# A change to a kernel

A Trainium2 kernel in raw Bass. Each change is traced through the code before it is run; then its result is given, and at the end why.

## The inputs

From the reference program:

~~~python
D_MODEL = 1024
BATCH = 1
SEQ = 128
DEPTH = 2
DEC_BATCH = 1
DEC_SEQ = 256
PAST_LEN = 128
GRID_W = 64
HEAD_DIM = 64
FOURIER_CH = D_MODEL // 4
FOURIER_GROUPS = 4
FOURIER_GW = FOURIER_CH // FOURIER_GROUPS
NA_DIM = D_MODEL - FOURIER_CH
NA_HEADS = NA_DIM // HEAD_DIM
NA_MAX_ROWS = 8
NA_COLS = 16
EVEN_IN = FOURIER_CH + 3 * NA_DIM
POOL_WINDOWS = (2, 4, 8, 16)
POOL_CH = D_MODEL // 4
POOL_GW = POOL_CH // len(POOL_WINDOWS)
RWKV_DIM = D_MODEL - POOL_CH
RWKV_HEADS = RWKV_DIM // HEAD_DIM
DECAY_LORA = 64
ICLR_LORA = 64
GATE_LORA = 128
RWKV_IN = 3 * RWKV_DIM + 2 * DECAY_LORA + 2 * ICLR_LORA + GATE_LORA
ODD_IN = POOL_CH + RWKV_IN
RW_SPLITS = (RWKV_DIM, 2 * RWKV_DIM, 3 * RWKV_DIM, 3 * RWKV_DIM + DECAY_LORA, 3 * RWKV_DIM + 2 * DECAY_LORA,
             3 * RWKV_DIM + 2 * DECAY_LORA + ICLR_LORA, 3 * RWKV_DIM + 2 * DECAY_LORA + 2 * ICLR_LORA)
D_FF = 2816
N_EXPERTS = 8
TOP_K = 2
D_FF_EXPERT = 1408
N_EVEN = (DEPTH + 1) // 2
N_ODD = DEPTH // 2
~~~

The reference program's inputs, by name, type and shape:

~~~text
x_prompt: float32 [1, 128, 1024]
x_sample: float32 [1, 256, 1024]
cache_na_k: float32 [1, 1, 128, 12, 64]
cache_na_v: float32 [1, 1, 128, 12, 64]
state_wkv: float32 [1, 1, 2, 12, 64, 64]
c: float32 [1, 1024]
c_ctx: float32 [1024]
mod_w: float32 [2, 1024, 6144]
mod_b: float32 [2, 6144]
norm_mix: float32 [2, 1024]
norm_ffn: float32 [2, 1024]
norm_final: float32 [1024]
na_w_in: float32 [1, 1024, 2560]
fourier_w: float32 [1, 4, 64, 64]
na_rel_bias: float32 [1, 12, 15, 31]
na_w_out: float32 [1, 1024, 1024]
ffn_w_gate: float32 [1, 1024, 2816]
ffn_w_up: float32 [1, 1024, 2816]
ffn_w_down: float32 [1, 2816, 1024]
rw_w_in: float32 [1, 1024, 2944]
pool_w: float32 [1, 4, 64, 64]
pool_scale: float32 [1, 256]
shift_mu: float32 [1, 2, 2688]
decay_w0: float32 [1, 2, 768]
decay_up: float32 [1, 2, 64, 768]
iclr_a0: float32 [1, 2, 768]
iclr_up: float32 [1, 2, 64, 768]
gate_up: float32 [1, 128, 768]
k_k: float32 [1, 768]
k_a: float32 [1, 768]
r_k: float32 [1, 12, 64]
gn_w: float32 [1, 768]
gn_b: float32 [1, 768]
rw_w_out: float32 [1, 1024, 1024]
router_w: float32 [1, 1024, 8]
router_b: float32 [1, 8]
moe_w_gate: float32 [1, 8, 1024, 1408]
moe_w_up: float32 [1, 8, 1024, 1408]
moe_w_down: float32 [1, 8, 1408, 1024]
~~~

## The kernel

This version passes the check below. Parts that the changes do not touch are left out, as marked.

~~~python
import math
from contextlib import ExitStack
import concourse.bass as bass
from concourse import mybir
F32 = mybir.dt.float32
F32R = mybir.dt.float32r
I32 = mybir.dt.int32
ALU = mybir.AluOpType
ACT = mybir.ActivationFunctionType
AX = mybir.AxisListType
P = 128
D = 1024
KT = D // P
SEQ, DEC = 128, 256
TOK = SEQ + DEC
TT = TOK // P
BANK = 512
HD = 64
PAIRS = 6
# ... lines 20 to 28 left out
C = 64
NCH = TOK // C
RMS_EPS, GN_EPS, L2_EPS = 1e-6, 64e-5, 1e-12
DECAY = math.exp(-0.5)
LEVELS = (2, 4, 8, 16, 32)
# ... lines 34 to 45 left out
def steps(names):
    names = list(names)
    place = {name: i for i, name in enumerate(names)}
    assert len(place) == len(names)
    given = []
    def inc(name):
        assert place[name] == len(given) % len(names), name
        given.append(name)
        return 1
    def at(name, j=0):
        return j * len(names) + place[name] + 1
    return inc, at
class Core:
    def __init__(self, nc, I, O):
        self.nc, self.I, self.O = nc, I, O
# ... lines 61 to 71 left out
        R.PS = whole.enter_context(nc.psum_tensor("banks", [P, 8, BANK], F32))
        R.B = [R.PS[:, i, :] for i in range(8)]
# ... lines 74 to 179 left out
def modulation(R, ahead, spread):
    nc = R.nc
    stack, sb = local(R)
    with stack:
# ... lines 184 to 190 left out
        squares, mean, root, rstd, scaled, x_turned = (R.early_sem(f"norm0_{n}") for n in ("squares", "mean", "root", "rstd", "scaled", "turned"))
# ... lines 192 to 322 left out
def fourier(R, ahead):
    nc = R.nc
    stack, sb = local(R)
    with stack:
# ... lines 327 to 331 left out
        w_in, tables, gw, zero = R.f_w_in, R.f_tables_in, R.early_sem("fw_group"), R.early_sem("fw_zero")
        pe_done = R.early_sem("fourier_pe_done")
        pe_inc, pe_at = steps([f"{w}{m}" for w in ("in", "chan", "spec", "out") for m in range(2)])
        act_done = R.early_sem("fourier_act_done")
        act_inc, act_at = steps([f"{w}{m}" for w in ("in", "chan", "spec", "out") for m in range(2)])
# ... lines 337 to 410 left out
def attention(R, ahead):
    nc = R.nc
    stack, sb = local(R)
    with stack:
# ... lines 415 to 421 left out
        S = sb("scores", [P, 2, TOK])
# ... lines 423 to 429 left out
        LAST = PAIRS - 1
        pairs = range(PAIRS)
# ... lines 432 to 441 left out
        pe_done = R.early_sem("attn_pe_done")
        pe_inc, pe_at = steps(["ck.0", "kp.0", "s0.0"] + [x for j in pairs for x in pe_turn(j)])
        def act_turn(j):
            for t in range(TT):
                yield f"exp{t}.{j}"
                if t == 0 and j:
                    yield f"out.{j - 1}"
                if t and j < LAST:
                    yield f"{'qk'[t - 1]}.{j + 1}"
                yield f"pt{t}.{j}"
        act_done = R.early_sem("attn_act_done")
        act_inc, act_at = steps(["q.0", "k.0"] + [x for j in pairs for x in act_turn(j)] + [f"out.{LAST}"])
# ... lines 454 to 461 left out
        dve_done = R.early_sem("attn_dve_done")
        dve_inc, dve_at = steps(["ck.0", "kp.0"] + [x for j in pairs for x in dve_turn(j)])
# ... lines 464 to 477 left out
        with nc.Block() as block:
# ... lines 479 to 689 left out
            def _(dve):
# ... lines 691 to 748 left out
                shift, scale = (R.B[7][:, i * 2 * KT:(i + 1) * 2 * KT].rearrange("p (k c) -> p k c", c=2) for i in range(2))
# ... lines 750 to 769 left out
def mixed_normed(R, ahead):
    nc = R.nc
    stack, sb = local(R)
    with stack:
# ... lines 774 to 781 left out
        done, gated = R.sem("mixed_done0"), R.sem("mixed_gated0")
# ... lines 783 to 788 left out
        with nc.Block() as block:
# ... lines 790 to 848 left out
            def _(dve):
# ... lines 850 to 855 left out
                def gate(u):
# ... lines 857 to 870 left out
                def rstd(a, b, n):
# ... lines 872 to 874 left out
                def scale(t):
# ... lines 876 to 902 left out
def dense_ffn(R):
    nc = R.nc
    stack, sb = local(R)
    with stack:
# ... lines 907 to 918 left out
        squares, mean, root, rstd = R.sem("norm2_squares"), R.sem("norm2_mean"), R.sem("norm2_root"), R.sem("norm2_rstd")
# ... lines 920 to 931 left out
        done, gated, added = R.sem("down_done"), R.sem("ffn_was_gated"), R.sem("ffn_was_added")
# ... lines 933 to 941 left out
        with nc.Block() as block:
# ... lines 943 to 985 left out
            def _(pe):
# ... lines 987 to 1002 left out
                def down(f):
# ... lines 1004 to 1006 left out
                    for u in range(6):
# ... lines 1008 to 1010 left out
                        if f == NF - 1:
                            mm.then_inc(done, 1)
# ... lines 1013 to 1043 left out
                for i, (col, c, _, _) in enumerate(gates):
                    if i == 7:
                        pe.wait_ge(gate_even, 1)
                    nc.tensor.matmul(R.B[gate_bank[i]][:, :], ones[:, :], A[:, c, col:col + BANK], start=True, stop=True).then_inc(summed, sums_inc(f"gate{i}"))
            @block.scalar
            def _(act):
# ... lines 1050 to 1085 left out
                nc.scalar.activation(rt[:, :], ms[:, :], ACT.Sqrt).then_inc(root, 1)
                act.wait_ge(rstd, 1)
                for t in (0, 2):
                    nc.scalar.activation(XN[:, t, :], R.X[:, t, :], ACT.Copy, scale=rs[:, t:t + 1]).then_inc(scaled, 1)
# ... lines 1090 to 1096 left out
                for i in range(0, 8, 2):
                    _, c, to, h = gates[i]
                    act.wait_ge(summed, sums_at(f"gate{i}"))
                    nc.scalar.activation(to[:, c, h * BANK:(h + 1) * BANK], R.B[gate_bank[i]][:, :], ACT.Copy).then_inc(gate_even, 1)
            @block.vector
            def _(dve):
# ... lines 1103 to 1139 left out
                for u in range(6):
                    t, h = divmod(u, 2)
                    dve.wait_ge(done, u + 1)
# ... lines 1143 to 1146 left out
                def columns(n):
                    dve.wait_ge(summed, sums_at(("mixer", "ffn")[n]))
                    shift, scale = (R.B[6][:, i * 2 * KT:(i + 1) * 2 * KT].rearrange("p (k c) -> p k c", c=2) for i in range(2))
# ... lines 1150 to 1154 left out
                dve.wait_ge(root, 1)
                nc.vector.reciprocal(rs[:, :], rt[:, :]).then_inc(rstd, 1)
                dve.wait_ge(rstd, 1)
# ... lines 1158 to 1167 left out
                for i in range(1, 8, 2):
                    _, c, to, h = gates[i]
                    dve.wait_ge(summed, sums_at(f"gate{i}"))
# ... lines 1171 to 1210 left out
def front_loads(R, sp):
    W = R.front[:, :].rearrange("p (k n) -> p k n", k=KT)
# ... lines 1213 to 1217 left out
def pool_lora(R, ahead):
    nc = R.nc
    stack, sb = local(R)
    with stack:
        W = R.front[:, :].rearrange("p (k n) -> p k n", k=KT)
# ... lines 1223 to 1235 left out
        pe_done = R.sem("pl_pe_done")
        pe_inc, pe_at = steps(["rows"] + [f"m{n}" for n in range(5)] + ["pool0", "pool1"])
        act_done = R.sem("pl_act_done")
        act_inc, act_at = steps(["rows"] + [f"m{n}" for n in range(5)])
        dve_done = R.sem("pl_dve_done")
        dve_inc, dve_at = steps(["zero", "self", "params", "s2", "s4", "s8", "s16", "mean", "dif"] + [f"{x}{n}" for n in (2, 3, 4) for x in ("mid", "prev", "z")])
        with nc.Block() as block:
            @block.sync
            def _(sp):
                sp.dma_start(inv[:, :, :], const(R, "inv_count").rearrange("p (a n) -> p a n", a=2)).then_inc(t_in, 16)
                sp.wait_ge(dve_done, dve_at("zero"))
# ... lines 1247 to 1269 left out
            def _(act):
# ... lines 1271 to 1288 left out
                act.wait_ge(dve_done, dve_at("zero"))
# ... lines 1290 to 1302 left out
            def _(dve):
# ... lines 1304 to 1321 left out
                nc.vector.memset(xs[0][:, :, :], 0.0).then_inc(dve_done, dve_inc("zero"))
# ... lines 1323 to 1367 left out
HALVES = (slice(0, 64), slice(64, 128))
# ... lines 1369 to 1397 left out
def rwkv(R):
    nc = R.nc
    stack, sb = local(R)
    with stack:
        W, up, s0, masks, merge, halves, chunk = (R.rkv_w, R.lora_up, R.state_in, R.score_masks, R.merge_masks, R.same_head,
# ... lines 1403 to 1412 left out
        lw, a = sb("log_decay", [P, 2, TOK]), sb("in_rate", [P, 2, TOK])
        L, D0, D1, LB = sb("log_sum", [P, 2, TOK]), sb("before_own", [P, 2, TOK]), sb("after_own", [P, 2, TOK]), sb("log_sum_back", [P, TOK])
        E3, E4 = (sb(n, [P, 2, TOK]) for n in ("growth", "decay_after"))
        kkr, sq, kk = (sb(n, [P, TOK]) for n in ("kk_raw", "kk_sq", "kk"))
        rn, rn2 = sb("kk_norm", [P, 2 * TT]), sb("out_norm", [P, 2 * TT])
        by_head, by_head2 = sb("kk_norm_by_head", [P, TOK]), sb("out_norm_by_head", [P, TOK])
        km, nka = sb("k_mod", [P, 2, TOK]), sb("neg_kk_a", [P, 2, TOK])
        be, kt = sb("beta", [P, 2, TOK]), sb("k_grown", [P, 2, TOK])
        Kc, Bc, rk = L, lw, D0
        gates, bonuses = sb("out_gate", [P, 3, TOK]), sb("bonus", [P, 2, TOK])
        E12s, ETs = sb("decay_before_and_to", [P, 2, 2, 2, TOK]), sb("chunk_decay", [P, 2, 2, NCH])
        TM = sb("token_major", [P, TT, 7, P])
        SQ = sb("scores_T", [P, TT, 4, 4, C])
        AT, Q1, BT, Q2 = (SQ[:, :, m] for m in range(4))
        T, TI, XM = in_front(TT, 4, C), in_front(TT, 4, C), sb("masked", [P, TT, 4, C])
        BV, U, MX = sb("B_v", [P, TT, 4, HD]), sb("corrected_v", [P, TT, 2, 2, HD]), sb("keys_mixed", [P, TT, 2, P])
        NN = T
        ST = sb("states", [P, 2, SLOTS, HD])
        OSs, so, y = sb("scan_out", [P, 2, TOK]), sb("state_out", [HD, 2, P]), mid
        B = R.B
        w_in, wv_in, up_in, s_in, c_in, stored = R.rk_w_in, R.v_w_in, R.lora_up_in, R.state_in_loaded, R.scan_consts_in, R.sem("state_stored")
        NL = len(LEVELS)
        LAST = PAIRS - 1
        projected, raw_ready = R.sem("rkv_projected"), R.sem("rkv_raw_ready")
        (proj_inc, proj_at), (raw_inc, raw_at) = steps("rkv"), steps("rkv")
        tiles = range(TT)
        pairs = range(PAIRS)
        def named(words, j):
            return [f"{w}.{j}" for w in words]
        def pe_turn(j):
            more = j < LAST
            yield from named([f"t0_{t}" for t in tiles] + [f"tm{t}{i}" for t in tiles for i in "ab"] + ["bonus"], j)
# ... lines 1445 to 1459 stand in the diff
                yield from named([f"{x}{s}_{n}" for x in "us" for n in range(4) if (s, n) in CHAIN_STEPS], j)
            yield from named(["vu", "out"], j)
            if more:
                yield from named(["p0", "p1"], j + 1)
            yield f"mean.{j}"
            if more:
                yield from named(["p2", "s0"], j + 1)
            yield from named(["states", "var"], j)
        pe_done = R.sem("scan_pe_done")
        pe_inc, pe_at = steps(named(["dec0", "dec1", "rate0", "rate1", "gate", "norm", "s0", "spread", "p0", "p1", "p2"], 0)
                              + [x for j in pairs for x in pe_turn(j)] + [f"spread2.{LAST}"])
        def act_turn(j):
            more = j < LAST
            yield from named([f"t0_{t}" for t in tiles] + [f"tm{t}{i}" for t in tiles for i in "ab"], j)
            if more:
                yield from named(["th0", "th1", "lw"], j + 1)
            for l in range(NL - 1):
# ... lines 1477 to 1492 stand in the diff
            if more:
                yield from named(["z0", "z1", "z", "kkr", "sq"], j + 1)
            yield f"bonus.{j}"
            for l in range(NL):
                for x in ("xm", "up"):
                    yield from named([f"{x}{l}_{t}" for t in tiles], j)
                    if more:
                        yield from named({(1, "xm"): ["L"], (2, "xm"): ["D"], (2, "up"): ["LB", "rn"], (4, "up"): ["kk", "km", "nka"]}.get((l, x), []), j + 1)
                    if j and (l, x) == (2, "up"):
                        yield f"rstd.{j - 1}"
# ... lines 1503 to 1509 left out
            if j:
                yield from named(["yb", "y"], j - 1)
            yield f"os.{j}"
            if more:
                yield from named(MASKED[0:3], j + 1)
            yield from named(["d", "dd"], j)
            if more:
                yield from named(MASKED[3:], j + 1)
            yield f"var.{j}"
        dve_done = R.sem("scan_dve_done")
        dve_inc, dve_at = steps(["ready"] + named(["z0", "z1", "z", "kkr", "sq", "zv0", "zv1", "zv", "L", "D", "LB", "rn", "kk", "km", "nka", "ops"]
# ... lines 1521 to 1527 stand in the diff
        two = lambda ap: ap.unsqueeze(1).broadcast_to([P, 2, TOK])
        raw_bank = lambda m, j: ((6, 7, 0), (3, 4, 5))[j][m] if j < 2 else (6, 7, 3)[m]
        lora_bank = lambda n, j: {"dec0": 3, "dec1": 4, "rate0": 5, "rate1": 2, "gate": 1, "norm": 6}[n] if j == 0 else \
            {"dec0": 6, "dec1": 7, "rate0": 6, "rate1": 7, "gate": 6, "norm": 7}[n]
        mix_banks, vu_banks = (3, 6), (4, 5)
        u_bank, state_bank = (lambda n: 0 if n < 2 else 4), (lambda n: 2 + n)
# ... lines 1534 to 1539 stand in the diff
            def _(sp):
                for j in range(1, PAIRS):
                    for m in range(3):
                        if m == 2 and j >= 3:
                            sp.wait_ge(pe_done, pe_at(f"states.{j - 3}"))
                            state_load(R, sp, j - 1)
                        sp.wait_ge(projected, proj_at("rkv"[m], j - 1))
                        rkv_load(R, sp, j, m)
                    if j == 1:
                        sp.wait_ge(pe_done, pe_at("s0.0"))
                        lora_up_load(R, sp, 1)
                        state_load(R, sp, 1)
                    else:
                        sp.wait_ge(pe_done, pe_at(f"gate.{j - 1}"))
                        lora_up_load(R, sp, j)
                sp.wait_ge(pe_done, pe_at(f"states.{LAST - 2}"))
                state_load(R, sp, LAST)
                sp.wait_ge(projected, proj_at("v", LAST))
# ... lines 1558 to 1563 stand in the diff
                    nc.gpsimd.tensor_tensor(Kc[:, :, :], km[:, :, :], E4[:, :, :], ALU.mult)
                    nc.gpsimd.tensor_tensor(Bc[:, :, :], nka[:, :, :], E4[:, :, :], ALU.mult).then_inc(pool_done, pool_inc(f"ops.{j}"))
                    nc.gpsimd.tensor_scalar(rk[:, 0, :], z[:, 0, :], of("r_k", j), None, ALU.mult).then_inc(pool_done, pool_inc(f"rk0.{j}"))
                    pool.wait_ge(pool_done, pool_at(f"rk0.{j}"))
                    nc.gpsimd.tensor_tensor(rk[:, 0, :], rk[:, 0, :], z[:, 1, :], ALU.mult).then_inc(pool_done, pool_inc(f"rk.{j}"))
                def store(j):
                    pool.wait_ge(act_done, act_at(f"states.{j}"))
# ... lines 1571 to 1581 stand in the diff
                def project(m, j, ks=range(KT)):
                    if ks[0] == 0:
                        pe.wait_ge(*((w_in, 32 * j + 32) if m < 2 else (wv_in, 16 * j + 16)))
                    for k in ks:
                        mm = nc.tensor.matmul(B[raw_bank(m, j)][:, 0:TOK], W[:, m, k, :], R.HT[:, k, :], start=(k == 0), stop=(k == KT - 1))
                    if ks[-1] == KT - 1:
                        mm.then_inc(projected, proj_inc("rkv"[m]))
                def lora(name, j):
                    m, d = (0, int(name[3])) if name[:3] == "dec" else (1, int(name[4])) if name[:4] == "rate" else (2, None)
                    h = slice(0, P) if d is None else HALVES[d]
                    nc.tensor.matmul(B[lora_bank(name, j)][:, 0:TOK], up[h, m, :], R.lora[h, m, :], start=True, stop=True)\
                        .then_inc(pe_done, pe_inc(f"{name}.{j}"))
                def norm(j):
                    pe.wait_ge(dve_done, dve_at(f"sq.{j}"))
                    head_sums(B[lora_bank("norm", j)]).then_inc(pe_done, pe_inc(f"norm.{j}"))
                def head_sums(bank):
                    for t in tiles:
                        mm = nc.tensor.matmul(bank[:, 2 * t:2 * t + 2], sq[:, t * P:(t + 1) * P], halves[:, 0:P:HD], start=True, stop=True)
                    return mm
                def spread(bank, by_token):
                    for t in tiles:
# ... lines 1603 to 1612 stand in the diff
                    for d in range(2):
                        mm = nc.tensor.transpose(first_bank(j)[:, d * HD:(d + 1) * HD], s0[:, d, :, :].rearrange("v h k -> v (h k)"), R.ident[0:HD, 0:HD])
                    return mm
                def scores(t, j):
                    E12 = E12s[:, j % 2]
                    for x, left in enumerate((be, kt)):
                        for d in range(2):
                            for cp in range(2):
                                cols = slice((2 * t + cp) * C, (2 * t + cp + 1) * C)
                                for h in range(2):
                                    out = B[score_banks[t][h]].rearrange("p (m d n) -> p m d n", m=4, d=2)
                                    mm = nc.tensor.matmul(out[HALVES[cp], 2 * x:2 * x + 2, d, :], left[HALVES[h], d, cols], E12[HALVES[h], :, d, cols],
                                                          start=True, stop=True)
                    mm.then_inc(pe_done, pe_inc(f"p{t}.{j}"))
                def turned_tokens(j):
                    ka = E12s[:, j % 2, 0]
                    pe.wait_ge(pool_done, pool_at(f"ops.{j}"))
# ... lines 1630 to 1681 left out
                def levels(j):
                    more = j < LAST
                    for l in range(NL):
                        for t in tiles:
# ... lines 1686 to 1688 left out
                            else:
                                mm = to_heads(lambda cp, q: AT[HALVES[cp], t, q, :], lambda cp, q: T[HALVES[cp], t, q, :], t)
                            mm.then_inc(pe_done, pe_inc(f"x{l}_{t}.{j}"))
                        if more and l == 0:
                            pe.wait_ge(up_in, 48 * j + 96)
                            pe.wait_ge(dve_done, dve_at(f"bonus.{j}"))
                            lora("dec0", j + 1)
                            pe.wait_ge(act_done, act_at(f"tm2b.{j}"))
                            lora("dec1", j + 1)
                        if more and l == 1:
                            pe.wait_ge(act_done, act_at(f"rate0.{j + 1}"))
# ... lines 1700 to 1705 stand in the diff
                                pe.wait_ge(act_done, act_at(f"tm{(1, 0, 2)[t]}{'bba'[t]}.{j}"))
                            if l == 0:
                                mm = blocks_times(B[3 + t], TI[:, t], XM[:, t])
                            elif l < NL - 1:
                                mm = to_chunks(TI[:, t], XM[:, t], t)
                            else:
                                mm = to_chunks(XM[:, t], TI[:, t], t, kept=TI[:, t])
                            mm.then_inc(pe_done, pe_inc(f"w{l}_{t}.{j}"))
                        if more and l == 0:
                            pe.wait_ge(act_done, act_at(f"th0.{j + 1}"))
# ... lines 1716 to 1736 stand in the diff
                                for cp in range(2):
                                    mm = nc.tensor.matmul(B[mix_banks[cp]][HALVES[h], at], TM[HALVES[cp], t, d, HALVES[h]], TI[HALVES[cp], t, 2 * d + h, :],
# ... lines 1739 to 1745 stand in the diff
                    for s in range(4):
                        now = [n for n in range(4) if (s, n) in CHAIN_STEPS]
                        if s == 2 and j:
                            pe.wait_ge(dve_done, dve_at(f"s1_3.{j}"))
                            out_norms(j - 1)
                        for n in now:
                            _, d, chunks, first = CHAINS[n]
                            t, cp = divmod(chunks[s], 2)
# ... lines 1754 to 1765 left out
                        for n in now:
                            _, d, chunks, first = CHAINS[n]
                            t, cp = divmod(chunks[s], 2)
# ... lines 1769 to 1778 left out
                def outputs(j):
# ... lines 1780 to 1792 left out
                    mm.then_inc(pe_done, pe_inc(f"vu.{j}"))
# ... lines 1794 to 1801 left out
                def turn(j):
                    more = j < LAST
                    for t in tiles:
# ... lines 1805 to 1807 left out
                        if t == 1:
                            pe.wait_ge(act_done, act_at(f"s0.{j}"))
                        blocks_turned(B[t], TI[:, t]).then_inc(pe_done, pe_inc(f"t0_{t}.{j}"))
                    turned_tokens(j)
                    pe.wait_ge(pool_done, pool_at(f"rk.{j}"))
                    if j:
                        pe.wait_ge(act_done, act_at(f"states.{j - 1}"))
                    nc.tensor.matmul(B[6][:, 0:TOK], halves[:, :], rk[:, 0, :], start=True, stop=True).then_inc(pe_done, pe_inc(f"bonus.{j}"))
# ... lines 1816 to 1819 left out
                    if more:
                        pe.wait_ge(dve_done, dve_at(f"ops.{j + 1}"))
# ... lines 1822 to 1825 left out
                    if more:
# ... lines 1827 to 1830 left out
                        first_states(j + 1).then_inc(pe_done, pe_inc(f"s0.{j + 1}"))
                    for d in range(2):
                        mm = nc.tensor.transpose(B[6][0:HD, d * P:(d + 1) * P], ST[:, d, 2, :], R.ident[:, :])
                    mm.then_inc(pe_done, pe_inc(f"states.{j}"))
# ... lines 1835 to 1849 left out
                first_states(0).then_inc(pe_done, pe_inc("s0.0"))
# ... lines 1851 to 1855 left out
                pe.wait_ge(dve_done, dve_at("ops.0"))
                pe.wait_ge(act_done, act_at("gate.0"))
# ... lines 1858 to 1864 left out
            def _(act):
# ... lines 1866 to 1878 left out
                def decay(j):
                    tanh(0, j)
                    act.wait_ge(act_done, act_at(f"th1.{j}"))
                    nc.scalar.activation(lw[:, :, :], lw[:, :, :], ACT.Copy, scale=-DECAY / 2, bias=-DECAY / 2).then_inc(act_done, act_inc(f"lw.{j}"))
                def rate(j):
                    tanh(1, j)
                    act.wait_ge(act_done, act_at(f"rate1.{j}"))
                    nc.scalar.activation(a[:, :, :], a[:, :, :], ACT.Copy, scale=0.5, bias=0.5).then_inc(act_done, act_inc(f"a.{j}"))
                    act.wait_ge(act_done, act_at(f"a.{j}"))
                    if j:
                        act.wait_ge(pool_done, pool_at(f"ops.{j - 1}"))
                    nc.scalar.activation(km[:, :, :], a[:, :, :], ACT.Identity, scale=of("k_a", j), bias=of("one_less_k_a", j))\
                        .then_inc(act_done, act_inc(f"fac.{j}"))
                def gate(j):
                    act.wait_ge(pe_done, pe_at(f"gate.{j}"))
                    nc.scalar.activation(gates[:, j % 3, :], B[lora_bank("gate", j)][:, 0:TOK], ACT.Copy).then_inc(act_done, act_inc(f"gate.{j}"))
# ... lines 1895 to 1918 stand in the diff
                        act.wait_ge(pool_done, pool_at(f"ops.{j - 1}"))
                    nc.scalar.activation(E4[:, 0, :], D1[:, 0, :], ACT.Exp)
                    nc.scalar.activation(E4[:, 1, :], D0[:, 1, :], ACT.Exp).then_inc(act_done, act_inc(f"exp.{j}"))
                def root2(j):
                    act.wait_ge(dve_done, dve_at(f"var.{j}"))
                    nc.scalar.activation(rn2[:, :], rn2[:, :], ACT.Sqrt).then_inc(act_done, act_inc(f"root2.{j}"))
                def first_states(j):
                    act.wait_ge(pe_done, pe_at(f"s0.{j}"))
                    nc.scalar.activation(ST[:, :, 3, :], first_bank(j).rearrange("p (d n) -> p d n", d=2), ACT.Copy).then_inc(act_done, act_inc(f"s0.{j}"))
                def turn(j):
                    more = j < LAST
                    for t in tiles:
# ... lines 1931 to 1933 left out
                        nc.scalar.activation(T[:, t, :, :], four(B[t][:, 0:256]), ACT.Copy).then_inc(act_done, act_inc(f"t0_{t}.{j}"))
# ... lines 1935 to 1940 left out
                    if more:
                        decay(j + 1)
                    for l in range(NL - 1):
                        for t in tiles:
                            act.wait_ge(pe_done, pe_at(f"tr{l}_{t}.{j}"))
                            nc.scalar.activation(TI[:, t, :, :].rearrange("p (d s) n -> p d s n", d=2), crossing(t), ACT.Copy)\
                                .then_inc(act_done, act_inc(f"tr{l}_{t}.{j}"))
                        if more and l == 0:
                            rate(j + 1)
                        if l == 1 and j:
                            root2(j - 1)
# ... lines 1952 to 1967 stand in the diff
                    i.then_inc(act_done, act_inc(f"mx.{j}"))
                    for t in tiles:
                        act.wait_ge(pe_done, pe_at(f"nn{t}.{j}"))
                        nc.scalar.activation(NN[:, t, :, :], four(B[t][:, 256:512]), ACT.Copy).then_inc(act_done, act_inc(f"nn{t}.{j}"))
                    if j + 2 < PAIRS:
                        copy_raw(0, j + 2)
                        copy_raw(1, j + 2)
                    act.wait_ge(pe_done, pe_at(f"vu.{j}"))
                    if j >= 2:
                        act.wait_ge(dve_done, dve_at(f"yn.{j - 2}"))
                    for cp in range(2):
                        i = nc.scalar.activation(OSs[:, j % 2, :].rearrange("p (t c n) -> p t c n", t=TT, c=2)[:, :, cp, :],
                                                 B[vu_banks[cp]][:, 0:TT * C].rearrange("p (t n) -> p t n", t=TT), ACT.Copy)
                    i.then_inc(act_done, act_inc(f"vu.{j}"))
                    act.wait_ge(pe_done, pe_at(f"states.{j}"))
                    if j:
                        act.wait_ge(stored, 32 * j)
                    nc.scalar.activation(so[:, :, :], B[6][0:HD, 0:2 * P].rearrange("p (d n) -> p d n", d=2), ACT.Copy).then_inc(act_done, act_inc(f"states.{j}"))
                    if more:
                        first_states(j + 1)
                    if j + 2 < PAIRS:
                        copy_raw(2, j + 2)
                act.wait_ge(dve_done, dve_at("ready"))
                for m in range(3):
                    copy_raw(m, 0)
                decay(0)
# ... lines 1994 to 2000 stand in the diff
                for m in range(3):
                    copy_raw(m, 1)
# ... lines 2003 to 2009 stand in the diff
                def shifted_keys(j):
                    dve.wait_ge(raw_ready, raw_at("k", j))
                    if j:
                        dve.wait_ge(pool_done, pool_at(f"rk.{j - 1}"))
                    for m, name in enumerate("rk"):
# ... lines 2015 to 2017 left out
                    for m, name in enumerate("rk"):
# ... lines 2019 to 2047 left out
                def log_sum(j, d):
                    dve.wait_ge(act_done, act_at(f"lw.{j}"))
                    i = v.tensor_tensor_scan(L[:, d, :], chunk[:, :], lw[:, d, :], 0.0, ALU.mult, ALU.add)
                    if d:
                        i.then_inc(dve_done, dve_inc(f"L.{j}"))
                def before_own(j):
                    dve.wait_ge(dve_done, dve_at(f"L.{j}"))
                    v.tensor_tensor(D0[:, :, :], L[:, :, :], lw[:, :, :], ALU.subtract)
                def after_own(j):
                    by_chunk = lambda x: x[:, :, :].rearrange("p d (c n) -> p (d c) n", n=C)
                    v.tensor_tensor(by_chunk(D1), by_chunk(L)[:, :, C - 1:C].broadcast_to([P, 2 * NCH, C]), by_chunk(L), ALU.subtract).then_inc(dve_done, dve_inc(f"D.{j}"))
                def backward(j):
                    dve.wait_ge(dve_done, dve_at(f"D.{j}"))
                    v.tensor_tensor(LB[:, :], D1[:, 1, :], lw[:, 1, :], ALU.add).then_inc(dve_done, dve_inc(f"LB.{j}"))
                def key_norm(j):
                    dve.wait_ge(act_done, act_at(f"root.{j}"))
                    v.reciprocal(rn[:, :], rn[:, :]).then_inc(dve_done, dve_inc(f"rn.{j}"))
                def keys(j):
                    dve.wait_ge(pe_done, pe_at(f"spread.{j}"))
                    v.tensor_tensor(kk[:, :], kkr[:, :], B[lora_bank("norm", j)][:, 0:TOK], ALU.mult).then_inc(dve_done, dve_inc(f"kk.{j}"))
                    dve.wait_ge(act_done, act_at(f"fac.{j}"))
                    v.tensor_tensor(km[:, :, :], km[:, :, :], two(z[:, 1, :]), ALU.mult).then_inc(dve_done, dve_inc(f"km.{j}"))
                    dve.wait_ge(dve_done, dve_at(f"kk.{j}"))
                    if j:
                        dve.wait_ge(pool_done, pool_at(f"ops.{j - 1}"))
# ... lines 2073 to 2087 left out
                def operand(j, which):
                    E1, E2 = E12s[:, j % 2, 0], E12s[:, j % 2, 1]
                    dve.wait_ge(act_done, act_at(f"exp.{j}"))
# ... lines 2091 to 2097 left out
                    else:
                        v.tensor_tensor(E2, E2, two(z[:, 0, :]), ALU.mult).then_inc(dve_done, dve_inc(f"ops.{j}"))
# ... lines 2100 to 2116 left out
                def out_norm(j):
                    dve.wait_ge(act_done, act_at(f"root2.{j}"))
                    v.reciprocal(rn2[:, :], rn2[:, :]).then_inc(dve_done, dve_inc(f"rstd.{j}"))
# ... lines 2120 to 2129 left out
                def chains(j):
                    for s in range(4):
                        now = [n for n in range(4) if (s, n) in CHAIN_STEPS]
                        for n in now:
                            _, d, chunks, _ = CHAINS[n]
                            t, cp = divmod(chunks[s], 2)
# ... lines 2136 to 2143 left out
                        for n in now:
# ... lines 2145 to 2148 left out
                            else:
                                dve.wait_ge(act_done, act_at(f"s0.{j}"))
                            v.scalar_tensor_tensor(out=ST[:, d, first + s + 1, :], in0=ST[:, d, first + s, :], scalar=ETs[:, j % 2, d, chunks[s]:chunks[s] + 1],
                                                   in1=B[state_bank(n)][:, HD:2 * HD], op0=ALU.mult, op1=ALU.add).then_inc(dve_done, dve_inc(f"s{s}_{n}.{j}"))
# ... lines 2153 to 2162 left out
                def turn(j):
                    more = j < LAST
                    if more:
                        shifted_keys(j + 1)
                    dve.wait_ge(pe_done, pe_at(f"bonus.{j}"))
                    v.tensor_tensor(bonuses[:, j % 2, :], z[:, 2, :], B[6][:, 0:TOK], ALU.mult).then_inc(dve_done, dve_inc(f"bonus.{j}"))
                    for l in range(NL):
# ... lines 2170 to 2175 left out
                        for t in tiles:
# ... lines 2177 to 2182 left out
                            i.then_inc(dve_done, dve_inc(f"up{l}_{t}.{j}"))
# ... lines 2184 to 2191 left out
                    dve.wait_ge(act_done, act_at(f"vu.{j}"))
# ... lines 2193 to 2196 left out
                    v.scalar_tensor_tensor(out=OSs[:, j % 2, :], in0=B[4][:, 0:TOK], scalar=-1.0 / HD, in1=OSs[:, j % 2, :], op0=ALU.mult, op1=ALU.add).then_inc(dve_done, dve_inc(f"d.{j}"))
# ... lines 2198 to 2202 left out
                    v.tensor_scalar(rn2[:, :], B[4][:, 0:2 * TT], 1.0 / HD, GN_EPS, ALU.mult, ALU.add).then_inc(dve_done, dve_inc(f"var.{j}"))
# ... lines 2204 to 2246 left out
    before, ones, item, lower = R.router_consts
# ... lines 2248 to 2251 left out
def routed(R):
    nc = R.nc
    stack, sb = local(R)
    with stack:
# ... lines 2256 to 2264 left out
        done, gated = R.sem("mixed_done1"), R.sem("mixed_gated1")
# ... lines 2266 to 2270 left out
        (RW, rb), (before, ones, item, lower), one = R.router, R.router_consts, sb("router_one", [1, P])
# ... lines 2272 to 2283 left out
        pe_done = R.sem("route_pe_done")
        pe_inc, pe_at = steps(["logits", "rank"])
        act_done = R.sem("route_act_done")
        act_inc, act_at = steps(["exp"])
        dve_done = R.sem("route_dve_done")
        dve_inc, dve_at = steps(["one", "lg", "m1", "eq1", "pr1", "rm1", "o1", "lg2", "m2", "eq2", "pr2", "rm2", "o2", "mask", "df",
                                 "cnt", "nb1", "nb2", "nb", "end", "start", "rank", "rowp", "row", "place", "own1", "own2",
                                 "past", "ex", "ex7", "items", "den", "g1", "g2"])
        ORDER = [(k, t) for k in range(KT - 2) for t in range(TT)] + [(6, 0), (6, 1), (7, 0), (6, 2), (7, 1), (7, 2)]
        with nc.Block() as block:
# ... lines 2294 to 2314 left out
            def _(pe):
                for k, t in ORDER:
# ... lines 2317 to 2320 left out
                    for h in range(2):
# ... lines 2322 to 2325 left out
                        if k == KT - 1:
                            mm.then_inc(done, 1)
# ... lines 2328 to 2344 left out
                def by_token(t):
# ... lines 2346 to 2378 left out
            def _(act):
# ... lines 2380 to 2415 left out
                nc.scalar.activation(g2, df[:, :], ACT.Exp).then_inc(act_done, act_inc("exp"))
# ... lines 2417 to 2422 left out
            def _(dve):
# ... lines 2424 to 2435 left out
                def gate(u):
                    dve.wait_ge(done, u + 1)
# ... lines 2438 to 2450 left out
                def rstd(a, b, n):
# ... lines 2452 to 2454 left out
                def scale(t):
# ... lines 2456 to 2480 left out
                for n, (m, o) in enumerate(((m1, o1), (m2, o2)), 1):
# ... lines 2482 to 2485 left out
                    v.tensor_tensor(eq[:, :, :], eq[:, :, :], lower[:, :].unsqueeze(1).broadcast_to([P, TT, NE]), ALU.mult).then_inc(dve_done, dve_inc(f"pr{n}"))
# ... lines 2487 to 2527 left out
                v.tensor_tensor(past[:, :, :], item[0:1, :].unsqueeze(2).broadcast_to([1, ITEM_COLS, NE]),
                                end[0:1, :].unsqueeze(1).broadcast_to([1, ITEM_COLS, NE]), ALU.is_ge).then_inc(dve_done, dve_inc("past"))
# ... lines 2530 to 2541 left out
                dve.wait_ge(act_done, act_at("exp"))
# ... lines 2543 to 2583 left out
        B = R.B
# ... lines 2585 to 2848 left out
        both, part = sb("expert_outputs", [P, 2, TT, D]), sb("weighed_part", [P, TT, D])
        ss, ms, rt, rs = (sb(f"{w}_last", [P, TT]) for w in ("sumsq", "meansq", "root", "rstd"))
        act_done = R.sem("last_act_done")
        act_inc, act_at = steps([f"part{t}" for t in range(TT)] + [f"square{t}" for t in range(TT)] + ["root"])
        dve_done = R.sem("last_dve_done")
        dve_inc, dve_at = steps([f"{x}{t}" for t in range(TT) for x in ("sum", "gated", "x")] + ["mean", "rstd"] + [f"y{t}" for t in range(TT)])
# ... lines 2855 to 2901 left out
def constants(np):
# ... lines 2903 to 2914 left out
    both = np.stack([np.cos(ang), -np.sin(ang)]) / np.sqrt(DEC * 64)
# ... lines 2916 to 2923 left out
    pairs, merge = np.zeros((P, 2, 2, 2, C)), np.zeros((P, 2, 6, C))
# ... lines 2925 to 2956 left out
    I = {n[3:]: nc.dram_tensor(n, a.shape, mybir.dt.from_np(a.dtype), kind="ExternalInput").ap() for n, a in arrays.items()}
# ... lines 2958 to 2961 left out
~~~

## The check

Each version is built for the chip and then run in the instruction-level simulator with its race detector on. The run must end, and the outputs must be finite and agree with the reference within bounds. A version can fail by a data race, a semaphore race, a deadlock, NaN or inf, wrong values, a read of memory that it has not written, or a refusal by the build. The simulator fills memory that was never written with NaN and refuses most reads of bytes that still belong to an earlier tile. The race detector takes semaphore waits and drains, with what follows from them, as order. Queue order serves between TensorE's matmuls and transposes, except in the row-tile case below; on another engine it does not order a compute instruction's write after an earlier compute instruction's read, whatever the distance. It also counts as data races, when nothing orders them, two engines on one PSUM bank and 32-partition quadrant, reads included; two matmuls from different row tiles of one tiling mode into one bank and quadrant; and two Pool instructions in which different Q7 cores both read or both write the same 16 partitions, the cores being counted from each operand's start partition. A wait on an engine's compute instruction covers its earlier compute instructions. Most reads of SBUF or PSUM bytes last written under another tensor's name are refused, padding included.

## Change 1, to the kernel above

~~~diff
--- before.py
+++ after.py
@@ -1445,15 +1445,15 @@
             for l in range(NL):
                 yield from named([f"x{l}_{t}" for t in tiles], j)
                 if more:
-                    yield from named({0: ["dec0", "dec1"], 1: ["gate", "norm"]}.get(l, []), j + 1)
+                    yield from named({0: ["dec0", "dec1"], 1: ["gate", "norm"], 4: ["spread"]}.get(l, []), j + 1)
                 yield from named([f"w{l}_{t}" for t in tiles], j)
                 if more and l == 0:
                     yield from named(["rate0", "rate1"], j + 1)
-                if more and l == 3:
-                    yield f"spread.{j + 1}"
+                if l == 2:
+                    yield from named([f"bv{t}" for t in tiles], j)
                 if l < NL - 1:
                     yield from named([f"tr{l}_{t}" for t in tiles], j)
-            yield from named([f"bv{t}" for t in tiles] + ["mx"] + [f"nn{t}" for t in tiles], j)
+            yield from named(["mx"] + [f"nn{t}" for t in tiles], j)
             for s in range(4):
                 if s == 2 and j:
                     yield f"spread2.{j - 1}"
@@ -1477,16 +1477,18 @@
                 yield from named([f"tr{l}_{t}" for t in tiles], j)
                 if l == 1 and j:
                     yield f"root2.{j - 1}"
-                if l == 2 and j:
-                    yield f"heads2.{j - 1}"
                 if more:
-                    yield from named({0: ["rate0", "rate1", "a", "fac"], 1: ["root", "gate"], 2: ["heads", "E1"], 3: ["exp"]}[l], j + 1)
-            yield from named([f"bv{t}" for t in tiles] + ["mx"] + [f"nn{t}" for t in tiles] + ["vu", "states"], j)
+                    yield from named({0: ["rate0", "rate1", "a", "fac"], 1: ["root", "gate"], 2: ["ET"], 3: []}[l], j + 1)
+                if l == 3:
+                    yield from named([f"bv{t}" for t in tiles], j)
+                    if more:
+                        yield f"exp.{j + 1}"
+            yield from named(["mx"] + [f"nn{t}" for t in tiles] + ["vu", "states"], j)
             if more:
                 yield f"s0.{j + 1}"
         act_done = R.sem("scan_act_done")
-        act_inc, act_at = steps(named(["th0", "th1", "lw", "rate0", "rate1", "a", "fac", "gate", "root", "heads", "E1", "exp", "s0"], 0)
-                                + [x for j in pairs for x in act_turn(j)] + [f"root2.{LAST}", f"heads2.{LAST}"])
+        act_inc, act_at = steps(named(["th0", "th1", "lw", "rate0", "rate1", "a", "fac", "gate", "root", "ET", "exp", "s0"], 0)
+                                + [x for j in pairs for x in act_turn(j)] + [f"root2.{LAST}"])
         MASKED = [f"{n}{t}" for t in tiles for n in ("p", "m", "ti")]
         def dve_turn(j):
             more = j < LAST
@@ -1521,7 +1523,12 @@
                                                   + MASKED, 0)
                                 + [x for j in pairs for x in dve_turn(j)] + named(["rstd", "yn", "yb", "y"], LAST))
         pool_done = R.sem("scan_pool_done")
-        pool_inc, pool_at = steps(["zero"] + [x for j in pairs for x in named(["ops", "rk0", "rk"], j)])
+        def pool_turn(j):
+            if j:
+                yield f"heads2.{j - 1}"
+            if j < LAST:
+                yield from named(["heads", "ops", "rk0", "rk"], j + 1)
+        pool_inc, pool_at = steps(["zero"] + named(["heads", "ops", "rk0", "rk"], 0) + [x for j in pairs for x in pool_turn(j)] + [f"heads2.{LAST}"])
         st_out = R.O["new_state"][0, 0].rearrange("d h v k -> v d h k")
         of = lambda name, j: R.params[:, PARAMS.index(name), j:j + 1]
         four = lambda ap: ap.rearrange("p (q n) -> p q n", q=4)
@@ -1534,6 +1541,7 @@
         score_banks = ((0, 1), (2, 3), (5, 7))
         first_bank = lambda j: R.PS[:, 1 if j else 7, 256:256 + P]
         crossing = lambda t: R.PS[:, 2 * t:2 * t + 2, 0:2 * C].rearrange("p s (d n) -> p d s n", d=2)
+        value_place = lambda t: B[6 + t // 2][:, t % 2 * 256:t % 2 * 256 + 256]
         tm_bank = {"0a": 3, "0b": 5, "1a": 7, "1b": 3, "2a": 5, "2b": 7}
         with nc.Block() as block:
             @block.sync
@@ -1558,6 +1566,10 @@
                 mixed_loads(R, sp, 1, (0,))
             @block.gpsimd
             def _(pool):
+                def heads(done, by_token, channels, event):
+                    pool.wait_ge(dve_done, dve_at(done))
+                    nc.gpsimd.tensor_copy(channels[:, :].rearrange("p (h n) -> p h n", n=HD), by_token[:, :].unsqueeze(2).broadcast_to([P, 2 * TT, HD]))\
+                        .then_inc(pool_done, pool_inc(event))
                 def turn(j):
                     pool.wait_ge(dve_done, dve_at(f"nka.{j}"))
                     pool.wait_ge(act_done, act_at(f"exp.{j}"))
@@ -1571,11 +1583,16 @@
                     for d in range(2):
                         pool.dma_start(st_out[:, d, 2 * j:2 * j + 2, :], so[:, d, :].rearrange("v (h k) -> v h k", h=2)).then_inc(stored, 16)
                 nc.gpsimd.memset(ST[:, :, 0, :], 0.0).then_inc(pool_done, pool_inc("zero"))
+                heads("rn.0", rn, by_head, "heads.0")
                 turn(0)
                 for j in pairs:
+                    if j:
+                        heads(f"rstd.{j - 1}", rn2, by_head2, f"heads2.{j - 1}")
                     if j < LAST:
+                        heads(f"rn.{j + 1}", rn, by_head, f"heads.{j + 1}")
                         turn(j + 1)
                     store(j)
+                heads(f"rstd.{LAST}", rn2, by_head2, f"heads2.{LAST}")
                 pool.wait_ge(stored, 32 * PAIRS)
             @block.tensor
             def _(pe):
@@ -1603,10 +1620,10 @@
                         mm = nc.tensor.transpose(bank[:, t * P:(t + 1) * P], by_token[:, t * P:(t + 1) * P], R.ident[:, :])
                     return mm
                 def key_norms(j):
-                    pe.wait_ge(act_done, act_at(f"heads.{j}"))
+                    pe.wait_ge(pool_done, pool_at(f"heads.{j}"))
                     spread(B[lora_bank("norm", j)], by_head).then_inc(pe_done, pe_inc(f"spread.{j}"))
                 def out_norms(j):
-                    pe.wait_ge(act_done, act_at(f"heads2.{j}"))
+                    pe.wait_ge(pool_done, pool_at(f"heads2.{j}"))
                     spread(B[5], by_head2).then_inc(pe_done, pe_inc(f"spread2.{j}"))
                 def first_states(j):
                     pe.wait_ge(s_in, 32 * j + 32)
@@ -1700,6 +1717,9 @@
                             lora("gate", j + 1)
                             pe.wait_ge(act_done, act_at(f"rate1.{j + 1}"))
                             norm(j + 1)
+                        if more and l == 4:
+                            pe.wait_ge(act_done, act_at(f"bv2.{j}"))
+                            key_norms(j + 1)
                         for t in tiles:
                             pe.wait_ge(dve_done, dve_at(f"xm{l}_{t}.{j}"))
                             if l == 0:
@@ -1716,21 +1736,27 @@
                             lora("rate0", j + 1)
                             pe.wait_ge(act_done, act_at(f"th1.{j + 1}"))
                             lora("rate1", j + 1)
-                        if more and l == 3:
-                            key_norms(j + 1)
+                        if l == 2:
+                            mixed_values(j)
                         if l < NL - 1:
                             for t in tiles:
                                 pe.wait_ge(dve_done, dve_at(f"up{l}_{t}.{j}"))
                                 turned_to_heads(T[:, t], t).then_inc(pe_done, pe_inc(f"tr{l}_{t}.{j}"))
-                def products(j):
+                def mixed_values(j):
+                    pe.wait_ge(dve_done, dve_at(f"bonus.{j}"))
+                    pe.wait_ge(act_done, act_at(f"tm2b.{j}"))
+                    if j < LAST:
+                        pe.wait_ge(act_done, act_at(f"gate.{j + 1}"))
                     for t in tiles:
-                        pe.wait_ge(dve_done, dve_at(f"up{NL - 1}_{t}.{j}"))
                         for q in range(4):
                             for cp in range(2):
-                                mm = nc.tensor.matmul(B[t][HALVES[cp], q * HD:(q + 1) * HD], BT[HALVES[cp], t, q, :], TM[HALVES[cp], t, 6, HALVES[q % 2]],
+                                mm = nc.tensor.matmul(value_place(t)[HALVES[cp], q * HD:(q + 1) * HD], BT[HALVES[cp], t, q, :], TM[HALVES[cp], t, 6, HALVES[q % 2]],
                                                       start=True, stop=True)
                         mm.then_inc(pe_done, pe_inc(f"bv{t}.{j}"))
-                    for t in tiles:
+                def products(j):
+                    pe.wait_ge(act_done, act_at(f"bv2.{j}"))
+                    for t in (1, 0, 2):
+                        pe.wait_ge(dve_done, dve_at(f"up{NL - 1}_{t}.{j}"))
                         for d in range(2):
                             at = slice((2 * t + d) * C, (2 * t + d + 1) * C)
                             for h in range(2):
@@ -1739,7 +1765,6 @@
                                                           start=True, stop=True)
                     mm.then_inc(pe_done, pe_inc(f"mx.{j}"))
                     for t in tiles:
-                        pe.wait_ge(act_done, act_at(f"bv{t}.{j}"))
                         blocks_times(B[t][:, 256:512], TI[:, t], BV[:, t]).then_inc(pe_done, pe_inc(f"nn{t}.{j}"))
                 def chains(j):
                     ahead = j + 2 if j + 2 < PAIRS else None
@@ -1895,24 +1920,15 @@
                 def root(j):
                     act.wait_ge(pe_done, pe_at(f"norm.{j}"))
                     nc.scalar.activation(rn[:, :], B[lora_bank("norm", j)][:, 0:2 * TT], ACT.Sqrt, bias=eps[:, 0:1]).then_inc(act_done, act_inc(f"root.{j}"))
-                def key_heads(j):
-                    act.wait_ge(dve_done, dve_at(f"rn.{j}"))
-                    nc.scalar.activation(by_head[:, :].rearrange("p (h n) -> p h n", n=HD), rn[:, :].unsqueeze(2).broadcast_to([P, 2 * TT, HD]), ACT.Copy)\
-                        .then_inc(act_done, act_inc(f"heads.{j}"))
-                def out_heads(j):
-                    act.wait_ge(dve_done, dve_at(f"rstd.{j}"))
-                    nc.scalar.activation(by_head2[:, :].rearrange("p (h n) -> p h n", n=HD), rn2[:, :].unsqueeze(2).broadcast_to([P, 2 * TT, HD]), ACT.Copy)\
-                        .then_inc(act_done, act_inc(f"heads2.{j}"))
                 def grown(j):
-                    E1, ET = E12s[:, j % 2, 0], ETs[:, j % 2]
                     act.wait_ge(dve_done, dve_at(f"LB.{j}"))
-                    nc.scalar.activation(ET, L[:, :, C - 1:TOK:C], ACT.Exp)
-                    nc.scalar.activation(E3[:, 0, :], L[:, 0, :], ACT.Exp, scale=-1.0)
+                    nc.scalar.activation(ETs[:, j % 2], L[:, :, C - 1:TOK:C], ACT.Exp)
+                    nc.scalar.activation(E3[:, 0, :], L[:, 0, :], ACT.Exp, scale=-1.0).then_inc(act_done, act_inc(f"ET.{j}"))
+                def decayed(j):
+                    E1, E2 = E12s[:, j % 2, 0], E12s[:, j % 2, 1]
                     nc.scalar.activation(E3[:, 1, :], LB[:, :], ACT.Exp, scale=-1.0)
                     nc.scalar.activation(E1[:, 0, :], D0[:, 0, :], ACT.Exp)
-                    nc.scalar.activation(E1[:, 1, :], D1[:, 1, :], ACT.Exp).then_inc(act_done, act_inc(f"E1.{j}"))
-                def decayed(j):
-                    E2 = E12s[:, j % 2, 1]
+                    nc.scalar.activation(E1[:, 1, :], D1[:, 1, :], ACT.Exp)
                     nc.scalar.activation(E2[:, 0, :], L[:, 0, :], ACT.Exp)
                     nc.scalar.activation(E2[:, 1, :], LB[:, :], ACT.Exp)
                     if j:
@@ -1952,16 +1968,14 @@
                         if more and l == 1:
                             root(j + 1)
                             gate(j + 1)
-                        if l == 2 and j:
-                            out_heads(j - 1)
                         if more and l == 2:
-                            key_heads(j + 1)
                             grown(j + 1)
+                        if l == 3:
+                            for t in tiles:
+                                act.wait_ge(pe_done, pe_at(f"bv{t}.{j}"))
+                                nc.scalar.activation(BV[:, t, :, :], four(value_place(t)), ACT.Copy).then_inc(act_done, act_inc(f"bv{t}.{j}"))
                         if more and l == 3:
                             decayed(j + 1)
-                    for t in tiles:
-                        act.wait_ge(pe_done, pe_at(f"bv{t}.{j}"))
-                        nc.scalar.activation(BV[:, t, :, :], four(B[t][:, 0:256]), ACT.Copy).then_inc(act_done, act_inc(f"bv{t}.{j}"))
                     act.wait_ge(pe_done, pe_at(f"mx.{j}"))
                     for cp in range(2):
                         i = nc.scalar.activation(MX[:, :, :, HALVES[cp]], B[mix_banks[cp]][:, 0:TOK].rearrange("p (t d n) -> p t d n", t=TT, d=2), ACT.Copy)
@@ -1994,7 +2008,6 @@
                 rate(0)
                 gate(0)
                 root(0)
-                key_heads(0)
                 grown(0)
                 decayed(0)
                 first_states(0)
@@ -2003,7 +2016,6 @@
                 for j in pairs:
                     turn(j)
                 root2(LAST)
-                out_heads(LAST)
             @block.vector
             def _(dve):
                 v = nc.vector
~~~

### Trace

1. Hunks in order.
 - PE steps: `spread` moves from l=3 to between x4 and w4; `bv` moves to after w2.
 - ACT steps: `heads`, `E1` and `heads2` go, `ET` appears, and `bv` sits after tr3, before `exp`.
 - Pool steps: `heads`, `heads2` join.
 - `value_place`: bv0 at B[6] 0:256, bv1 at B[6] 256:512, bv2 at B[7] 0:256.
 - Pool body: copies rn to by_head and rn2 to by_head2.
 - PE norms: wait `pool_done`.
 - PE levels: new call places for `key_norms` and `mixed_values`.
 - PE `mixed_values`/`products`: new waits, t order (1,0,2).
 - ACT: head copies removed, E3[:,1] and E1 move to `decayed`, BV copies move to l=3.

2. Do the step lists match issue order?
 - PE, turn 0: x4 three times, `key_norms(1)`, w4. The list gives x4, spread.1, w4. After w2: bv0..2, then tr2, in both.
 - ACT, turn 1: tr1, root2.0, root.2, gate.2; tr2, ET.2; tr3, bv0..2, exp.2. The list agrees. At j=5, tr3 then bv then mx. Prologue: gate, root, ET, exp, s0; same.
 - Pool: zero, heads.0, ops.0, rk0.0, rk.0; j=0: heads.1, ops.1, rk0.1, rk.1; j=1: heads2.0, heads.2, and so on; j=5: heads2.4, then heads2.5. The list agrees.
 - Names: no printed line still waits on act `heads`, `heads2` or `E1`. Omitted lines cannot be checked for this.

3. Deadlock around the Pool queue?
 In turn j, PE waits at l=4 for heads.(j+1). Pool reaches it after `turn(j)`, `store(j-1)` (states.(j-1), past) and heads2.(j-1). The last waits for rstd.(j-1), which DVE gives at (2,"up") after root2.(j-1), given by ACT at l=1. rn.(j+1) precedes it on DVE and needs root.(j+1), also l=1. None of these needs w4. Turn 0: heads.0 is issued before `turn(0)`, which waits nka.0, which needs spread.0, which needs heads.0; no cycle. End: `store(LAST)` waits states.5, then heads2.5 waits rstd.5, which follows root2.5; PE's last spread is after its own states.5. No cycle.
 PE at l=4 also waits bv2.j. ACT gives it after tr3, which PE issued at l=3, and bv was issued at l=2. Gate.(j+1), waited for by `mixed_values`, is given at l=1. Closed.

4. Is the Pool copy legal? Source rn [128,6] broadcast to [128,6,64], destination by_head [128,384] viewed the same. 6·64=384. Both are SBUF, F32, starting at partition 0, so each Q7 core keeps its own partitions. GPSIMD `tensor_copy` is listed in the Trainium skill's GPSIMD reference, and PSUM is not touched.

5. Can rn be overwritten while Pool reads it? ACT `root(j+1)` writes rn after `pe_at(norm.(j+1))`. PE waited for pool heads.j in `key_norms(j)`, in the preceding turn, before issuing norm.(j+1), so the wait carries Pool's read.
 rn2: DVE writes var.j late in turn j, after PE's var matmul. PE passed `out_norms(j-1)` at s=2, which waited for heads2.(j-1). At the end no writer follows heads2.5.

6. Can by_head be rewritten while PE transposes it? Heads.(j+1) waits rn.(j+1) on DVE; DVE earlier ran `keys(j)`, waiting spread.j. A DVE wait on spread2.(j-2) before rstd.(j-1) would cover by_head2; yn.(j-2) consumes that spread, but its lines are left out. With that wait, the rstd event carries the order for Pool.

7. Removed cover: PE's wait on ACT `heads.0` also ordered ACT's root.0 read of B[6] before spread.0 writes there. Now heads.0 follows rn.0, and `key_norm` waits act root.0. Order remains. For spread2.5 into B[5], heads2.5 follows rstd.5, which follows root2.5, which comes after every ACT read of B[5], vu.5 included.

8. Banks 6 and 7 at l=2. Earlier users in turn j: bonus in B[6], read by DVE: waited. tm in B[7] (1a, 2b), read by ACT: tm2b waited. dec, rate, gate in 6 and dec, rate, norm in 7: ACT order ends root.(j+1), gate.(j+1), and gate is waited. At j=5 only bonus and tm apply. Older readers include states.(j-1) and `copy_raw`, earlier on ACT than tm2b.j; p2.j in B[7] is read by MASKED, before bonus.j. `crossing` spans banks 0 to 5, and w0 uses 3 to 5, so neither meets 6 or 7.

9. bv0 and bv1 share B[6]: may ACT copy bv0 while PE writes bv1? ACT waits only bv0 by name, but it first waits tr3_2.j, issued on PE after bv2. The wait covers the earlier matmuls. No conflict. Row tiles: cp=0 writes partitions 0-63 from rows 0-63, cp=1 writes 64-127 from rows 64-127; no quadrant gets both. Each matmul is a start/stop group on its own, so `first_mm` clearing the bank's bits does not disturb finished data (PSUM page of the Trainium skill).

10. Are BT and TM slot 6 ready at l=2? PE has waited xm2_t.j, behind all MASKED.j work on DVE, and tm2b.j covers the ACT token copies. BV was last read by nn of turn j-1, which ACT waited on before.

11. `products`: mx writes B[3] and B[6]. B[6], cp=1, puts row tile 64 onto partitions 0-63 where bv had row tile 0; the wait on bv2.j orders that through PE's bv semaphore. B[3]: the first trip is t=1 and waits up4_1. By `crossing`, t=1 owns banks 2,3 and t=2 owns 4,5; with 3+t, bank 3 is t=0, earlier on DVE. The `to_chunks` output line is left out, but both printed layouts are covered by up4_1. nn into banks 0 to 2 comes after up4_2, and its BV comes under the bv2 wait.

12. spread.(j+1) writes B[7] after ACT's bv2.j read. DVE reads it in kk.(j+1) at (4,"up"), waiting spread. mx uses bank 6, not 7. Later projection into B[7] needs kk.(j+1); that wait lies in omitted lines, and the value it needs keeps its DVE place.

13. `grown`/`decayed`: D0, L and LB are read later now. Pool overwrites L, lw and D0 (Kc, Bc, rk) only after exp.(j+1). DVE's `operand` waits exp too, so E3[:,1] and E1 are complete. The next `before_own` is a turn later, behind lw, which ACT issues after exp. ETs keeps its LB wait.

14. No fault is found. The riskiest access is the pair bv0/bv1 in one bank against ACT's copy, closed by `act.wait_ge(pe_done, pe_at(f"tr{l}_{t}.{j}"))` at l=3; second is mx into B[3], closed by up4_1. What remains is omitted lines naming `E1` or bank uses not printed. The forecast is a pass.

Verdict before the run: it passes the check (chance of passing: 88 in 100).

### Result

The version passed the check. It also gave the right result on a Trainium2 chip.

## Why change 1 passed

A near version failed with a data race:

~~~text
PsumBankConflict: PSUM bank conflict (core 0): PE WRITE(banks) and the earlier DVE READ(banks) both use PSUM bank 3, partitions 0-31, and nothing orders them: the earlier instruction is DVE instruction #560 and engine PE is only synchronized with DVE instructions through #559.
Prior Instruction I-10856 : DVE TensorCopy wait:S[scan_pe_done]>=72 out=[dt.float32@front_set+4492:[[5120, 128], [1, 256]]] in=[dt.float32@banks_set+1024:[[4096, 128], [64, 2], [512, 2], [1, 64]]]  update:S[scan_dve_done]++1
[cut]
~~~

From that version to this one:

~~~diff
--- before.py
+++ after.py
@@ -1755,5 +1755,6 @@
                         mm.then_inc(pe_done, pe_inc(f"bv{t}.{j}"))
                 def products(j):
-                    for t in tiles:
+                    pe.wait_ge(act_done, act_at(f"bv2.{j}"))
+                    for t in (1, 0, 2):
                         pe.wait_ge(dve_done, dve_at(f"up{NL - 1}_{t}.{j}"))
                         for d in range(2):
~~~

The easiest place to break is `products`. Its first matmuls write `B[mix_banks[cp]]`, banks 3 and 6, while DVE may still be reading the level results. `crossing(t)` covers banks 2t and 2t+1, so bank 3 belongs to t=1.

The near version ran `for t in tiles`, so it waited only for `up4_0` before writing bank 3. The message's DVE copy starts at element 1024 with a step of 512, which is banks 2 and 3. It waits for `scan_pe_done` >= 72. Counting the printed PE list (11 prologue steps, then turn 0) makes 72 `w4_1.0`, so #560 is the `up4_1.0` copy, and #559 is likely `up4_0.0`. The rule, one bank and 32-partition quadrant for two unordered engines, comes from the message, the check and the PSUM page of the Trainium skill.

Here `for t in (1, 0, 2)` makes the first wait `up4_1`, which also covers `up4_0`. The t=2 copy uses banks 4 and 5, so it may still run.

The other added line, `pe.wait_ge(act_done, act_at(f"bv2.{j}"))`, orders ACT's reads of bank 6 before mx writes there, and covers BV before `nn`. The near version lacked it too, but its message does not test it.

The trace in hindsight. The forecast was right. Step 11 decided it: it gave banks 2 and 3 to t=1 and closed bank 3 with `up4_1`, the very read that the near version's message names. Step 14 ranked the bv0/bv1 pair above this place; the pair's order through tr3_2 holds in the code, but no failing run shows its risk. Steps 6 and 12 leaned on left-out lines for by_head2 and for the later projection into B[7], and step 11 on the hidden `to_chunks` output. The pass settles those three for the simulator; the near message's banks 2 and 3 confirm the `to_chunks` layout. The right result on the chip supports the change as a whole and none of these orders singly.

To carry over. When a matmul is moved or its per-tile waits reordered, list for each PSUM bank it writes the last reader on another engine, and check that the wait before the first write covers that reader's tile, not merely the tile of the loop index.
